# A change to a kernel

A Trainium2 kernel in Tile for eight cores. Each change is traced through the code before it is run; then its result is given, and at the end why.

## The inputs

From the reference program:

~~~python
D_MODEL = 1024
BATCH = 1
SEQ = 2048
DEPTH = 1
D_INNER = 2 * D_MODEL
GLA_WIDTH = D_INNER // 2
MLSTM_WIDTH = D_INNER - GLA_WIDTH
GLA_HEADS = 4
GLA_KEY_WIDTH = GLA_WIDTH // 2
GLA_DK = GLA_KEY_WIDTH // GLA_HEADS
GLA_DV = GLA_WIDTH // GLA_HEADS
GLA_GATE_RANK = 16
GLA_GATE_TAU = 16.0
MLSTM_HEADS = 4
MLSTM_DH = MLSTM_WIDTH // MLSTM_HEADS
QKV_BLOCK = 4
QKV_NBLOCKS = MLSTM_WIDTH // QKV_BLOCK
CONV_WIDTH = 4
CHUNK = 64
EPS = 1e-6
SPLIT_SIZES = (GLA_KEY_WIDTH, GLA_KEY_WIDTH, GLA_WIDTH, GLA_WIDTH, GLA_GATE_RANK, MLSTM_WIDTH, MLSTM_WIDTH)
PROJ_WIDTH = sum(SPLIT_SIZES)
kernel_name = "hymba_style_gla_mlstm_hybrid"
_first_inputs = setup_float32
_narrow_inputs = setup_float32
~~~

The reference program's inputs, by name, type and shape, before any split over the cores:

~~~text
x: bfloat16 [1, 2048, 1024]
norm_g: bfloat16 [1024]
w_in: bfloat16 [1024, 5136]
w_gla_gate_up: bfloat16 [16, 512]
b_gla_gate: bfloat16 [512]
gla_norm_g: bfloat16 [4, 256]
conv_w: bfloat16 [4, 1024]
conv_b: bfloat16 [1024]
w_q_m: bfloat16 [256, 4, 4]
w_k_m: bfloat16 [256, 4, 4]
w_v_m: bfloat16 [256, 4, 4]
w_igate: bfloat16 [3072, 4]
b_igate: bfloat16 [4]
w_fgate: bfloat16 [3072, 4]
b_fgate: bfloat16 [4]
mlstm_norm_g: bfloat16 [4, 256]
mlstm_skip: bfloat16 [1024]
w_out: bfloat16 [2048, 1024]
final_norm_g: bfloat16 [1024]
~~~

## The kernel

This version passes the check below. Parts that the changes do not touch are left out, as marked.

~~~python
import contextlib
import numpy as np
import concourse.bass as bass
import concourse.tile as tile
from concourse import mybir
from concourse.libnrt import (
    PhysicalAddress,
    get_dma_mask_from_physical,
    logical_to_physical_core_id,
)
BF = mybir.dt.bfloat16
F32 = mybir.dt.float32
I32 = mybir.dt.int32
ACT = mybir.ActivationFunctionType
OP = mybir.AluOpType
POOL = mybir.EngineType.Pool
GROUPS = [list(range(8))]
T = 1024
NT = 8
EPS = 1e-6
# ... lines 21 to 43 left out
def kernel(tc: tile.TileContext, ins: dict, outs: list) -> None:
# ... lines 45 to 55 left out
    with st:
        P = st.enter_context(tc.sbuf_pool(name="persist", bufs=1))
        W = st.enter_context(tc.sbuf_pool(name="work", bufs=2))
        J = st.enter_context(tc.sbuf_pool(name="junkp", bufs=1))
        F4 = st.enter_context(tc.sbuf_pool(name="f4", bufs=4))
        T2 = st.enter_context(tc.sbuf_pool(name="t2", bufs=6))
# ... lines 62 to 65 left out
        def bank(dt=F32):
            return PA.tile([128, 512 if dt == F32 else 1024], dt, tag="bank", name="bank")
        def fill(dt=F32):
            return PB.tile([128, 512 if dt == F32 else 1024], dt, tag="fill", name="fill")
# ... lines 70 to 72 left out
        xp = [X4.tile([128, 2, 1024], BF, tag="x4", name=f"x{i}") for i in range(4)]
        uT = P.tile([128, 8, T], BF, name="uT")
        wbuf = P.tile([128, 8192], BF, name="wbuf")
        yrecv = [wbuf[:].rearrange("p (r d) -> p r d", r=8), uT[:]]
        cc = st.enter_context(
            tc.collective(
                replica_groups=GROUPS,
                shared_outs=[grecv[:], recvS[:]] + [o[:] for o in orecv] + [wbuf[:], uT[:]],
# ... lines 81 to 84 left out
        sy.dma_start(out=xp[0][:, 0:1, :], in_=xv[:, 0:1, :])
        sy.dma_start(out=xp[0][:, 1:2, :], in_=xv[:, 1:2, :])
        sy.dma_start(out=xp[1][:], in_=xv[:, 2:4, :])
        ident = P.tile([128, 256], F32, name="ident")
        s.dma_start(out=ident[:], in_=common_d[:, 0:256])
        vecb = P.tile([128, 25], BF, name="vecb")
        s.dma_start(out=vecb[:, 0:8], in_=ins["norm_g"][:].rearrange("(t p) -> p t", p=128))
        halo = T2.tile([3, 1024], BF, tag="t2", name="halo")
# ... lines 93 to 95 left out
        def wload(wt, off, n):
            sy.dma_start(out=wt, in_=w_in[:, bass.ds(off, n)].rearrange("(k p) n -> p k n", p=128))
        wxm = P.tile([128, 8, 256], BF, name="wxm")
        wload(wxm[:], 3088 + h * 256, 256)
        sy.dma_start(out=xp[2][:], in_=xv[:, 4:6, :])
        sy.dma_start(out=xp[3][:], in_=xv[:, 6:8, :])
        ctab = P.tile([128, common_np.shape[1] - 256], F32, name="ctab_s")
        sy.dma_start(out=ctab[:], in_=common_d[:, 256:])
        for t in range(2):
            g.dma_start(out=vecb[:, 8 + t * 4 : 12 + t * 4],
                        in_=ins["conv_w"][:, bass.ds(h * 256 + t * 128, 128)].rearrange("k p -> p k"))
        g.dma_start(out=vecb[:, 16:18], in_=ins["conv_b"][bass.ds(h * 256, 256)].rearrange("(t p) -> p t", p=128))
# ... lines 108 to 122 left out
        for off, n, src in [
# ... lines 124 to 127 left out
        ]:
            g.dma_start(out=vecb[:, off : off + n], in_=src)
        bg = P.tile([128, 2], BF, name="bg")
        for gi, nm in enumerate(("b_igate", "b_fgate")):
            g.dma_start(out=bg[:, gi : gi + 1], in_=ins[nm][bass.ds(h, 1)].partition_broadcast(128))
        wup = P.tile([16, 128], BF, name="wup")
        g.dma_start(out=wup[:], in_=ins["w_gla_gate_up"][:, bass.ds(h * 128, 128)])
        wvr = wbuf[:, 0:2176].rearrange("p (k n) -> p k n", k=8)
        wk = wbuf[:, 2176:3200].rearrange("p (k n) -> p k n", k=8)
        wzg = wbuf[:, 3200:5248].rearrange("p (k n) -> p k n", k=8)
        wzm = wbuf[:, 5248:7296].rearrange("p (k n) -> p k n", k=8)
        v.memset(wbuf[:, 7296:8192], 0.0)
# ... lines 140 to 149 stand in the diff
        def load_wouts():
            for q in range(4):
                sy.dma_start(out=wouts[:, q * 4 : q * 4 + 4, :],
                             in_=w_out[q * 512 : (q + 1) * 512, :].rearrange("(k p) n -> p k n", p=128))
        trif = ctab[:, 0:128]
        pbias = ctab[:, 128:256]
        onesf = ctab[:, 256:384]
        cmask = ctab[0:16, 384:400]
        sel7 = ctab[0:16, 400:528]
        idf = ident[:, 0:128]
        blkf = ident[:, 128:256]
        flag = htab[:, 0:1]
        idb = P.tile([128, 128], BF, name="idb")
        v.tensor_copy(out=idb[:], in_=idf)
        trii = trif.bitcast(I32)
        epsb = P.tile([128, 1], F32, name="epsb")
        v.memset(epsb[:], EPS)
        oneb = P.tile([128, 1], F32, name="oneb")
        v.memset(oneb[:], 1.0)
        zero1 = P.tile([128, 1], F32, name="zero1")
        v.memset(zero1[:], 0.0)
        lnq = P.tile([128, 1], F32, name="lnq")
        v.memset(lnq[:], -0.5 * float(np.log(128.0)))
# ... lines 173 to 184 stand in the diff
        def rms_stats(dst, src, n, t):
            junk = J.tile([128, 1024], BF, tag=f"junk{t % 2}", name="junk")
            if t % 2 == 0:
                s.activation(junk[0:n, :], src, ACT.Square, scale=1.0 / 32, accum_out=dst)
            else:
                v.scalar_tensor_tensor(out=junk[0:n, :], in0=src, scalar=1.0 / 1024, in1=src,
# ... lines 191 to 199 stand in the diff
                for k2 in range(4):
                    for t in range(2):
                        pe.transpose(tw[kk][:, k2 * 256 + t * 128 : k2 * 256 + (t + 1) * 128],
                                     xp[p][:, t, (kk * 4 + k2) * 128 : (kk * 4 + k2 + 1) * 128], idb[:])
            return tw
        def tr_ev(p, tw):
            for k2 in range(4):
                for kk in range(2):
                    k = kk * 4 + k2
                    dst = uT[:, k, p * 256 : (p + 1) * 256]
                    src = tw[kk][:, k2 * 256 : (k2 + 1) * 256]
                    if kk == 0:
# ... lines 212 to 232 stand in the diff
                pe.matmul(bk[:], wxm[:, k, t * 128 : (t + 1) * 128], uT[:, k, n * 512 : (n + 1) * 512],
# ... lines 234 to 302 stand in the diff
        for q in range(6):
            v.tensor_tensor(
                out=bd[:, q, :].rearrange("p (n e) -> p n e", e=4),
                in0=blkf.rearrange("p (n e) -> p n e", e=4),
                in1=bd4[:, q, :].unsqueeze(1).to_broadcast([128, 32, 4]), op=OP.mult)
        def conv(n, t):
            bk = bank()
            for k in range(4):
                pe.matmul(bk[:], dg[:, t, k, :], xmT[:, t, n * 512 + k : n * 512 + k + 512],
                          start=(k == 0), stop=(k == 3))
            s.activation(cT[:, t, n * 512 : (n + 1) * 512], bk[:], ACT.Silu, bias=vec[:, 16 + t : 17 + t])
        conv(0, 0)
        conv(0, 1)
        bdt_ps = fill(BF)
        for q in range(6):
            pe.transpose(bdt_ps[:, q * 128 : (q + 1) * 128], bd[:, q, :], idb[:])
        bdt = T2.tile([128, 1024], BF, tag="t2", name="bdt")
# ... lines 320 to 325 stand in the diff
        for t in range(2):
            pe.matmul(wg_ps[:, t * 8 : t * 8 + 8], bdq(t), wg4[:, :, t, 0, :], start=True, stop=False)
            pe.matmul(wg_ps[:, t * 8 : t * 8 + 8], bdq(2 + t), wg4[:, :, t, 1, :], start=False, stop=True)
            pe.matmul(wg_ps[:, 16 + t * 8 : 24 + t * 8], bdq(4 + t), wg4[:, :, t, 2, :], start=True, stop=True)
        for t in range(2):
            pe.matmul(wg_ps[:, 128 + t * 128 : 256 + t * 128], bdq(2 + t), bdq(t), start=True, stop=True)
        wgc = P.tile([128, 32], BF, name="wgc")
        v.tensor_copy(out=wgc[:], in_=wg_ps[:, 0:32])
# ... lines 334 to 343 stand in the diff
            for t in range(2):
                pe.matmul(gsl, cT[:, t, c * 128 : (c + 1) * 128], wgc[:, t * 8 : t * 8 + 8], start=(t == 0), stop=False)
            for t in range(2):
                pe.matmul(gsl, xmT[:, t, 3 + c * 128 : 3 + (c + 1) * 128], wgc[:, 16 + t * 8 : 24 + t * 8],
                          start=False, stop=(t == 1))
        gpart = P.tile([128, 4, 2, 8, 2], F32, name="gpart")
        for a in range(2):
            v.tensor_copy(out=gpart[:, :, a, :, :],
                          in_=gps[:, 0:64].rearrange("p (c q e) -> p e c q", c=8, q=2))
        inc = cc.remote_dma_broadcast_einops(
            grecv[:], gpart[:].rearrange("p e a c q -> p (e a c q)"), remote_sem=cc.sems[0],
            rearrange="R p (S q) -> S p R q", sizes={"q": 16})
        cc.wait_inc(cc.sems[0], inc, acquire=[grecv[:]])
        vm = P.tile([128, NT, 257], BF, name="vm")
        g.memset(vm[:, :, 256:257], 1.0)
        stg = J.tile([128, 8, 128], BF, tag="junk0", name="stg")
        g.memset(stg[:], 0.0)
# ... lines 361 to 367 stand in the diff
                        in_=grecv[:].rearrange("p (e a) j -> p (a j) e", a=2),
                        axis=mybir.AxisListType.X, op=OP.add)
        ia = P.tile([128, 16], F32, name="ia")
        lm = P.tile([128, 16], F32, name="lm")
        gsv = gsum[:].rearrange("p a c q -> p (a c) q")
        v.tensor_scalar(out=lm[:], in0=gsv[:, :, 1], scalar1=bg[:, 1:2], scalar2=None, op0=OP.add)
        v.tensor_scalar(out=ia[:], in0=gsv[:, :, 0], scalar1=bg[:, 0:1], scalar2=None, op0=OP.add)
        s.activation(lm[:], lm[:], ACT.Softplus, scale=-1.0)
        v.memset(wouts[:, 0:16:4, 0:1], 0.0)
        load_wouts()
        for t in range(6, 8):
            vr_ev(t, vr_mm(t))
        def vm_step(t2):
            bk = fill()
            for t in (0, 1):
                tt = t2 * 2 + t
                for c in range(2):
                    pe.matmul(bk[:, t * 256 + c * 128 : t * 256 + (c + 1) * 128],
                              xmT[:, c, 3 + tt * 128 : 3 + (tt + 1) * 128], bd[:, 4 + c, :], start=True, stop=True)
# ... lines 387 to 393 stand in the diff
        rT = T2.tile([16, T], BF, tag="t2", name="rT")
        v.tensor_copy(out=rT[:], in_=rps[0:16, :])
        vm_step(0)
        vm_step(1)
        tot = P.tile([128, 16], F32, name="tot")
        v.tensor_copy(out=tot[:], in_=bps[:, 16:32])
        inc_ = P.tile([128, 16], F32, name="inc_")
        v.tensor_tensor_scan(out=inc_[:], data0=tot[:], data1=zero1[:].to_broadcast([128, 16]), initial=0.0,
                             op0=OP.add, op1=OP.add)
        Bt = P.tile([128, 16], F32, name="Bt")
        v.tensor_tensor(out=inc_[:], in0=inc_[:], in1=tot[:], op=OP.subtract)
        v.tensor_tensor(out=Bt[:], in0=bps[:, 0:16], in1=inc_[:], op=OP.add)
        gt = P.tile([128, 16], F32, name="gt")
        v.tensor_tensor(out=gt[:], in0=ia[:], in1=Bt[:], op=OP.add)
        L = F4.tile([128, T], F32, tag="f4", name="L")
        Sp = F4.tile([128, T], F32, tag="f4", name="Sp")
        for n in range(2):
            sl = slice(n * 512, (n + 1) * 512)
            zp = bank()
            pe.matmul(zp[:], wup[:], rT[:, sl], start=True, stop=True)
# ... lines 414 to 444 stand in the diff
        v.tensor_copy(out=gT[:], in_=gtp[0:16, 0:128])
        v.tensor_tensor_scan(out=cm[:], data0=gT[:], data1=gT[:], initial=-1e30, op0=OP.max, op1=OP.max)
        dgm = P.tile([16, 16], F32, name="dgm")
        v.tensor_scalar(out=dgm[:], in0=idf[0:16, 0:16], scalar1=cm[:, 127:128], scalar2=None, op0=OP.mult)
        cps = bank()
        pe.matmul(cps[0:16, 0:16], onesf[0:16, 0:16], dgm[:], start=True, stop=True)
        F(4)
        def scan(n):
            sl = slice(n * 512, (n + 1) * 512)
            v.tensor_tensor_scan(out=Sp[:, sl], data0=L[:, sl], data1=zero1[:].to_broadcast([128, 512]),
                                 initial=0.0 if n == 0 else Sp[:, 511:512], op0=OP.add, op1=OP.add)
        off = P.tile([16, 16], F32, name="off")
        v.tensor_tensor(out=off[:], in0=cps[0:16, 0:16], in1=cmask, op=OP.add)
        om = P.tile([16, 1], F32, name="om")
        v.tensor_reduce(out=om[:], in_=off[:], axis=mybir.AxisListType.X, op=OP.max)
        Mx = P.tile([16, 128], F32, name="Mx")
        v.tensor_scalar(out=Mx[:], in0=cm[:], scalar1=om[:], scalar2=0.0, op0=OP.max, op1=OP.max)
        mtp = bank()
        pe.transpose(mtp[:, 0:16], Mx[:], idf[0:16, 0:16])
        pe.matmul(mtp[:, 16:17], sel7, Mx[:, 127:128], start=True, stop=True)
        mb = [bank(), bank()]
        for c in range(8):
# ... lines 467 to 473 stand in the diff
            s.copy(nM[:, n * 4 : n * 4 + 4, :].rearrange("p c t -> p (c t)"), mb[n][:])
        F(8)
        mt = P.tile([128, 16], F32, name="mt")
        v.tensor_tensor(out=mt[:], in0=mtp[:, 0:16], in1=Bt[:], op=OP.subtract)
        Mp = P.tile([128, 9], F32, name="Mp")
        v.tensor_scalar(out=Mp[:, 0:1], in0=mtp[:, 16:17], scalar1=flag, scalar2=None, op0=OP.mult)
        Sp3 = Sp[:].rearrange("p (c t) -> p c t", t=128)
        rf = P.tile([128, 9], F32, name="rf")
        v.tensor_copy(out=rf[:, 0:8], in_=Sp3[:, :, 63])
        v.tensor_copy(out=rf[:, 8:9], in_=Sp[:, T - 1 : T])
        eg2 = P.tile([128, 16], F32, name="eg2")
        v.tensor_tensor(out=eg2[:, 0:8], in0=rf[:, 0:8], in1=rf[:, 1:9], op=OP.subtract)
        v.tensor_scalar(out=eg2[:, 8:16], in0=rf[:, 0:8], scalar1=-1.0, scalar2=None, op0=OP.mult)
# ... lines 487 to 493 stand in the diff
        injg = eg2[:, 8:16]
        v.tensor_copy(out=Mp[:, 1:9], in_=nM[:, :, 127])
        def own(name, src):
            d = P.tile([128, 8], F32, name=name + "d")
            o = P.tile([128, 8], F32, name=name)
            v.tensor_tensor(out=d[:], in0=src[:, 8:16], in1=src[:, 0:8], op=OP.subtract)
            v.scalar_tensor_tensor(out=o[:], in0=d[:], scalar=flag, in1=src[:, 0:8], op0=OP.mult, op1=OP.add)
            return o
# ... lines 502 to 504 left out
        v.tensor_tensor(out=mex[:, 0, :], in0=gow[:], in1=Mp[:, 1:9], op=OP.subtract)
        v.tensor_tensor(out=mex[:, 1, :], in0=Mp[:, 0:8], in1=Mp[:, 1:9], op=OP.subtract)
        v.tensor_scalar(out=mex[:, 2, :], in0=mow[:], scalar1=-2.0,
                        scalar2=float(np.log(EPS)), op0=OP.mult, op1=OP.add)
        s.activation(mex[:], mex[:], ACT.Exp)
        wkx = mex[:, 0, :]
        dec = mex[:, 1, :]
        enm = mex[:, 2, :]
# ... lines 513 to 520 stand in the diff
        F(4)
        kps = bank(BF)
        for c in range(8):
            pe.transpose(kps[:, c * 128 : (c + 1) * 128], kg[:, c * 128 : (c + 1) * 128], idb[:])
        s.copy(ktk[:], kps[:])
        Q = P.tile([128, 2, 256], F32, name="Q")
        Rb = P.tile([128, 8, 256], BF, name="Rb")
        sendS = P.tile([128, 770], BF, name="sendS")
        C = P.tile([128, 2, 2, 257], F32, name="C")
        Cb = P.tile([128, 8, 2, 257], BF, name="Cb")
        def km_step(c):
            bk = bank()
            for d in range(2):
                pe.matmul(bk[:, d * 128 : (d + 1) * 128], cT[:, d, c * 128 : (c + 1) * 128], kq[:, d, :],
                          start=True, stop=True)
            km = W.tile([128, 256], BF, tag="km", name="km")
            s.activation(km[:], bk[:, 0:256], ACT.Copy, scale=wkx[:, c : c + 1])
# ... lines 538 to 544 stand in the diff
                v.scalar_tensor_tensor(out=Q[:, c % 2, :], in0=Q[:, (c - 1) % 2, :], scalar=eg[:, c - 1 : c],
                                       in1=bk[:, 0:256], op0=OP.mult, op1=OP.add)
            s.activation(Rb[:, c + 1, :] if c < 7 else sendS[:, 0:256], Q[:, c % 2, :], ACT.Copy,
                         scale=eg[:, c : c + 1])
        def ml_state(c, km):
            for d in range(2):
                bk = bank()
                pe.matmul(bk[:, 0:257], km[:, d * 128 : (d + 1) * 128], vm[:, c, :], start=True, stop=True)
                nx = (c + 1) % 2
                if c == 0:
                    v.tensor_copy(out=C[:, nx, d, :], in_=bk[:, 0:257])
                else:
                    dst = C[:, nx, d, :] if c < 7 else sendS[:, 256 + d * 257 : 256 + (d + 1) * 257]
                    v.scalar_tensor_tensor(out=dst, in0=C[:, c % 2, d, :], scalar=dec[:, c : c + 1],
                                           in1=bk[:, 0:257], op0=OP.mult, op1=OP.add)
                if c < 7:
                    if d == 0:
                        g.tensor_copy(out=Cb[:, c + 1, d, :], in_=C[:, nx, d, :])
                    else:
                        s.copy(Cb[:, c + 1, d, :], C[:, nx, d, :])
        kmT = X4.tile([128, 2, T], BF, tag="x4", name="kmT")
        def kmT_step(j):
            d, n = j // 2, j % 2
            tw = bank()
            pe.matmul(tw[:], kq[:, d, :], cT[:, d, n * 512 : (n + 1) * 512], start=True, stop=True)
            s.copy(kmT[:, d, n * 512 : (n + 1) * 512], tw[:])
        qe = T2.tile([128, T], BF, tag="t2", name="qe")
        wib = T2.tile([128, T], BF, tag="t2", name="wib")
        wib2 = T2.tile([128, T], BF, tag="t2", name="wib2")
        qgi = T2.tile([128, T], BF, tag="t2", name="qgi")
        E = F4.tile([128, 8, 128], F32, tag="f4", name="E")
        Eb = J.tile([128, 8, 128], BF, tag="junk1", name="Eb")
        qg = P.tile([128, T], BF, name="qg")
        qw = X4.tile([128, 2, T], BF, tag="x4", name="qw")
        qwi = X4.tile([128, 2, T], BF, tag="x4", name="qwi")
        def loop_extra(c):
            if c == 0:
                s.activation(wib[:], wi[:].rearrange("p c t -> p (c t)"), ACT.Exp, scale=-1.0)
            elif c == 2:
                s.activation(wib2[:], nM[:].rearrange("p c t -> p (c t)"), ACT.Exp, scale=-1.0, bias=Mp[:, 0:1])
            elif c == 4:
                s.activation(qe[:], df[:], ACT.Exp, scale=-1.0 / 16, bias=lnq[:])
            elif c == 6:
                s.activation(Eb[:], E[:], ACT.Exp, scale=-1.0)
            if c in (1, 2):
                g.tensor_tensor(out=qw[:, c - 1, :], in0=cT[:, c - 1, :], in1=wib[:], op=OP.mult)
            if c in (4, 5):
                g.tensor_tensor(out=qwi[:, c - 4, :], in0=cT[:, c - 4, :], in1=wib2[:], op=OP.mult)
# ... lines 593 to 595 left out
            if c == 5:
                v.tensor_tensor(out=qg[:], in0=qraw[:], in1=qe[:], op=OP.mult)
            if c >= 6:
                for q in range(4 * (c - 6), 4 * (c - 6) + 4):
                    v.tensor_scalar(out=qgi[:, q * 128 : (q + 1) * 128], in0=qg[:, q * 128 : (q + 1) * 128],
                                    scalar1=injg[:, q : q + 1], scalar2=None, op0=OP.mult)
        kms = km_step(0)
        F(4)
# ... lines 604 to 610 stand in the diff
                kmT_step(c)
            if len(state["pend"]) > 1 or c % 2 == 1:
                if state["pend"]:
                    ev_one()
            F(2)
            loop_extra(c)
        rs = cc.sems[1]
        for arm in tc.SwitchCoreId([POOL], n=512):
            ph = logical_to_physical_core_id((arm.logical ^ 1) % 128, arm.node_id_4, trn_type="TRN2")
            pa = PhysicalAddress.from_phys(ph)
            cc.remote_dma(recvS[:], sendS[:], remote_sem=rs, pid=pa.pnc, routing_id=arm.pa.rid,
                          dma_engine_mask=0xFFFF)
        cc.wait_inc(rs, 16, acquire=[recvS[:]])
        while state["pend"]:
            ev_one()
        def silu_z(c, n):
            sl = slice(n * 512, (n + 1) * 512)
            s.activation(szT[:, c : c + 2, sl], szT[:, c : c + 2, sl], ACT.Silu)
        xres = P.tile([128, 2, 1024], BF, name="xres")
        for r in range(2):
            for a in range(2):
                sy.dma_start(out=xres[a * 64 : (a + 1) * 64, r, :],
                             in_=x[bass.ds(pid * 64 + (a * 1024 + r * 512), 64), :])
        ini = P.tile([128, 770], BF, name="ini")
# ... lines 635 to 637 left out
        PO = st.enter_context(tc.psum_pool(name="po", bufs=4))
        PC = st.enter_context(tc.psum_pool(name="pc", bufs=1))
        oT = [T2.tile([128, 2, 512], BF, tag="t2", name=f"oT{r}") for r in range(4)]
        def fill2():
            return PC.tile([128, 512], F32, tag="acc", name="accf")
        yout = [None, None]
        state["fill"] = fill2
        def cs(c):
            return slice(c * 128, (c + 1) * 128)
        def spair():
            return PZ.tile([128, 2, 128], F32, tag="sp", name="sp")
        def gla_a(pr):
            c0 = pr * 2
            sp = spair()
            for i in range(2):
                pe.matmul(sp[:, i, :], kg[:, cs(c0 + i)], qg[:, cs(c0 + i)], start=True, stop=True)
            v.copy_predicated(out=stg[:, c0 : c0 + 2, :], mask=trii.unsqueeze(1).to_broadcast([128, 2, 128]),
                              data=sp[:])
            return None
        def gla_b(pr, sm):
            c0 = pr * 2
# ... lines 659 to 665 stand in the diff
            return [og[:, 0:256], og[:, 256:512]]
        def gla_q(pr, views):
            ss = W.tile([128, 2], F32, tag="ssg", name="ssg")
            for i in range(2):
                j1 = W.tile([128, 256], BF, tag="j1", name="j1")
# ... lines 671 to 677 stand in the diff
                s.activation(on[:, i, :], views[i][:, 0:256], ACT.Copy, scale=ss[:, i : i + 1])
            return on
        def tr_step(on):
            tp = PT.tile([128, 512], BF, tag="tp", name="tp")
            for e in range(2):
                for i in range(2):
                    pe.transpose(tp[:, (e * 2 + i) * 128 : (e * 2 + i + 1) * 128], on[:, i, e * 128 : (e + 1) * 128], idb[:])
            return tp
        def gla_c(pr, tp):
            c0 = pr * 2
            r, o2 = pr // 2, (pr % 2) * 256
            for e in range(2):
                v.scalar_tensor_tensor(out=oT[r][:, e, o2 : o2 + 256], in0=tp[:, e * 256 : (e + 1) * 256],
                                       scalar=vec[:, 22 + e : 23 + e], in1=szT[:, e, c0 * 128 : c0 * 128 + 256],
                                       op0=OP.mult, op1=OP.mult)
            if pr % 2 == 1:
                exchange(r)
        def ml_a(pr):
            c0 = pr * 2
            sp = spair()
            for i in range(2):
                for d in range(2):
                    pe.matmul(sp[:, i, :], kmT[:, d, cs(c0 + i)], cT[:, d, cs(c0 + i)], start=(d == 0), stop=(d == 1))
            sm = W.tile([128, 2, 128], BF, tag="sm", name="sm")
            v.tensor_tensor(out=sm[:], in0=sp[:], in1=Eb[:, c0 : c0 + 2, :], op=OP.mult)
            return sm
        def ml_b(pr, sm):
            c0 = pr * 2
            views = []
            for i in range(2):
                c = c0 + i
                omm = PO.tile([128, 512], F32, tag="o", name="om")
# ... lines 710 to 716 left out
                views.append(omm)
            return views
        def ml_q(pr, views):
            ss = W.tile([128, 2], F32, tag="ssm", name="ssm")
            dn = W.tile([128, 2], F32, tag="dn", name="dn")
            for i in range(2):
                s.activation(dn[:, i : i + 1], views[i][:, 256:257], ACT.Square, scale=float(EPS ** 0.5))
                j1 = W.tile([128, 256], BF, tag="j1", name="j1")
                s.activation(j1[:], views[i][:, 0:256], ACT.Square, scale=1.0 / 16, accum_out=ss[:, i : i + 1])
            return ss, dn
        def ml_r(pr, ss, dn):
            c0 = pr * 2
            for i in range(2):
                v.scalar_tensor_tensor(out=ss[:, i : i + 1], in0=dn[:, i : i + 1], scalar=enm[:, c0 + i : c0 + i + 1],
                                       in1=ss[:, i : i + 1], op0=OP.max, op1=OP.add)
            rsq(ss[:])
        def ml_c(pr, tp):
            c0 = pr * 2
            r, o2 = pr // 2, (pr % 2) * 256
            tmp = W.tile([128, 2, 256], BF, tag="tmp", name="tmp")
            tsl = slice(c0 * 128, c0 * 128 + 256)
            for e in range(2):
                v.scalar_tensor_tensor(out=tmp[:, e, :], in0=tp[:, e * 256 : (e + 1) * 256],
                                       scalar=vec[:, 20 + e : 21 + e], in1=sc[:, e, tsl], op0=OP.mult, op1=OP.add)
            v.tensor_tensor(out=oT[2 + r][:, :, o2 : o2 + 256], in0=tmp[:], in1=szT[:, 2:4, tsl], op=OP.mult)
            if pr % 2 == 1:
                exchange(2 + r)
        def exchange(q):
            rs = cc.sems[2 + q]
# ... lines 746 to 789 stand in the diff
            rs = cc.sems[6 + r]
            for arm in tc.SwitchCoreId([POOL], n=512):
                rk = arm.logical % 8
                b0 = arm.logical - rk
                phs = [logical_to_physical_core_id((b0 + i) % 128, arm.node_id_4, trn_type="TRN2") for i in range(8)]
                masks = [get_dma_mask_from_physical(phs[i], phs[0]) for i in range(8)]
                if rk == 0:
                    cc.wait_inc(rs, sum(bin(m).count("1") for m in masks[1:]), acquire=[yrecv[r]])
                else:
                    pa = PhysicalAddress.from_phys(phs[0])
                    cc.remote_dma(yrecv[r][:, rk, :], yo[:], remote_sem=rs, pid=pa.pnc,
                                  routing_id=arm.pa.rid, dma_engine_mask=masks[rk])
# ... lines 802 to 826 left out
        v.tensor_scalar(out=ini[:], in0=recvS[:], scalar1=flag, scalar2=None, op0=OP.mult)
        silu_z(0, 0)
        B(0)
        Rr(0)
        for u in range(NU):
            on = on_step(vs[u], qs[u][0])
            if u + 1 < NU:
                B(u + 1)
            if u + 2 < NU:
                A(u + 2)
            if u + 1 < NU:
                Rr(u + 1)
# ... lines 839 to 867 stand in the diff
            sync = P.tile([1, 2], BF, name="sync")
            sy.dma_start(out=sync[:], in_=orecv[3][0:1, 0, 0, 0:2])
            store(0)
            own_rows(1)
            store(1)
        man.__exit__(None, None, None)
~~~

## The check

Each version is built for the chip and then run in the instruction-level simulator with its race detector on. The run must end, and the outputs must be finite and agree with the reference within bounds. A version can fail by a data race, a semaphore race, a deadlock, NaN or inf, wrong values, a read of memory that it has not written, or a refusal by the build. The simulator fills memory that was never written with NaN and refuses most reads of bytes that still belong to an earlier tile. Tile gives a tile its slot at its first write; tiles of one tag take their slots in the order in which the code first writes them, while other ready work may be reordered; a deadlock over slots is found when the kernel is built.

## Change 1, to the kernel above

~~~diff
--- before.py
+++ after.py
@@ -140,10 +140,10 @@
         wq = T2.tile([128, 8, 128], BF, tag="t2", name="wq")
         wload(wvr[:, :, 256:272], 3072, 16)
         wload(wvr[:, :, 0:256], 1024 + h * 256, 256)
+        wload(wq[:], h * 128, 128)
         wload(wk, 512 + h * 128, 128)
         wload(wzg, 2048 + h * 256, 256)
         wload(wzm, 4112 + h * 256, 256)
-        wload(wq[:], h * 128, 128)
         wouts = P.tile([128, 16, 1024], BF, name="wouts")
         fg = P.tile([128, 1024], BF, name="fg")
         sy.dma_start(out=fg[:], in_=ins["final_norm_g"][:].partition_broadcast(128))
@@ -173,12 +173,9 @@
         nhalf = P.tile([128, 4], F32, name="nhalf")
         v.memset(nhalf[:], -0.5)
         warm = P.tile([128, 1], F32, name="warm")
-        s.activation(warm[:], oneb[:], ACT.Silu)
+        s.activation(warm[:], oneb[:], ACT.Sqrt)
         vec = P.tile([128, 25], F32, name="vec")
         v.tensor_copy(out=vec[:, 0:8], in_=vecb[:, 0:8])
-        g.tensor_copy(out=vec[:, 18:25], in_=vecb[:, 18:25])
-        nbg = P.tile([128, 1], F32, name="nbg")
-        g.tensor_scalar(out=nbg[:], in0=vecb[:, 24:25], scalar1=-1.0, scalar2=None, op0=OP.mult)
         ssq = P.tile([128, 9], F32, name="ssq")
         rstd = P.tile([128, 9], F32, name="rstd")
         hT = P.tile([128, 8, 3], BF, name="hT")
@@ -191,9 +188,9 @@
                                        op0=OP.mult, op1=OP.mult, accum_out=dst)
         def rsq(d):
             g.tensor_tensor(out=d, in0=d, in1=nhalf[0 : d.shape[0], 0 : d.shape[1]], op=OP.pow)
-        def rstd_of(dst, src):
-            v.tensor_scalar(out=dst, in0=src, scalar1=EPS, scalar2=None, op0=OP.add)
-            rsq(dst)
+        def rstd_of(dst, src, n=128):
+            s.activation(dst, src, ACT.Sqrt, bias=epsb[0:n, :])
+            v.reciprocal(out=dst, in_=dst)
         def transposes(p):
             tw = [fill(BF), fill(BF)]
             for kk in range(2):
@@ -212,21 +209,16 @@
                         s.activation(dst, src, ACT.Copy, scale=vec[:, k : k + 1])
                     else:
                         v.tensor_scalar(out=dst, in0=src, scalar1=vec[:, k : k + 1], scalar2=None, op0=OP.mult)
-        rB = P.tile([128, T], F32, name="rB")
         xmT = P.tile([128, 2, 3 + T], BF, name="xmT")
         cT = P.tile([128, 2, T], BF, name="cT")
         def stats(p):
             for t in (2 * p, 2 * p + 1):
                 rms_stats(ssq[:, t : t + 1], xp[p][:, t % 2, :], 128, t)
-        def rstds(n):
-            sl = slice(n * 4, n * 4 + 4)
-            rstd_of(rstd[:, sl], ssq[:, sl])
-        def rows(n):
-            bk = bank()
-            for t in range(4):
-                pe.matmul(bk[:, t * 128 : (t + 1) * 128],
-                          rstd[:, n * 4 + t : n * 4 + t + 1].to_broadcast([128, 128]), idf, start=True, stop=True)
-            s.copy(rB[:, n * 512 : (n + 1) * 512], bk[:])
+        def norm_x(p):
+            rstd_of(rstd[:, 2 * p : 2 * p + 2], ssq[:, 2 * p : 2 * p + 2])
+            for t in range(2):
+                v.tensor_scalar(out=xp[p][:, t, :], in0=xp[p][:, t, :], scalar1=rstd[:, 2 * p + t : 2 * p + t + 1],
+                                scalar2=None, op0=OP.mult)
         def xm_mm(n, t):
             bk = bank()
             for k in range(8):
@@ -234,69 +226,104 @@
                           start=(k == 0), stop=(k == 7))
             return bk
         def xm_ev(n, t, bk):
-            v.tensor_tensor(out=xmT[:, t, 3 + n * 512 : 3 + (n + 1) * 512], in0=bk[:],
-                            in1=rB[:, n * 512 : (n + 1) * 512], op=OP.mult)
+            dst = xmT[:, t, 3 + n * 512 : 3 + (n + 1) * 512]
+            if t == 0:
+                s.copy(dst, bk[:])
+            else:
+                v.tensor_copy(out=dst, in_=bk[:])
         man = tc.manual_schedule(engines={mybir.EngineType.PE, mybir.EngineType.Activation, mybir.EngineType.DVE, POOL})
         man.__enter__()
         hn = T2.tile([3, 1024], BF, tag="t2", name="hn")
+        stats(0)
+        norm_x(0)
+        stats(1)
+        t0 = transposes(0)
+        norm_x(1)
+        tr_ev(0, t0)
+        t1 = transposes(1)
         rms_stats(ssq[0:3, 8:9], halo[:], 3, 0)
-        rstd_of(rstd[0:3, 8:9], ssq[0:3, 8:9])
+        rstd_of(rstd[0:3, 8:9], ssq[0:3, 8:9], 3)
+        stats(2)
+        norm_x(2)
+        tr_ev(1, t1)
         v.tensor_scalar(out=hn[:], in0=halo[:], scalar1=rstd[0:3, 8:9], scalar2=flag[0:3, :],
                         op0=OP.mult, op1=OP.mult)
-        t0 = transposes(0)
-        t1 = transposes(1)
-        tr_ev(0, t0)
-        stats(0)
-        tr_ev(1, t1)
         b00 = xm_mm(0, 0)
         t2 = transposes(2)
+        stats(3)
+        norm_x(3)
+        tr_ev(2, t2)
+        b01 = xm_mm(0, 1)
         t3 = transposes(3)
-        tr_ev(2, t2)
-        stats(1)
-        tr_ev(3, t3)
         hb = bank(BF)
         for k in range(8):
             pe.transpose(hb[:, k * 4 : k * 4 + 3], hn[:, k * 128 : (k + 1) * 128], idb[0:3, 0:3])
+        xm_ev(0, 0, b00)
+        tr_ev(3, t3)
         v.tensor_tensor(out=hT[:], in0=hb[:, 0:32].rearrange("p (k c) -> p k c", c=4)[:, :, 0:3],
                         in1=vec[:, 0:8].unsqueeze(2).to_broadcast([128, 8, 3]), op=OP.mult)
-        b01 = xm_mm(0, 1)
-        rstds(0)
-        rows(0)
-        stats(2)
+        xm_ev(0, 1, b01)
         hps = bank()
         for t in range(2):
             for k in range(8):
                 pe.matmul(hps[:, t * 4 : t * 4 + 3], wxm[:, k, t * 128 : (t + 1) * 128], hT[:, k, :],
                           start=(k == 0), stop=(k == 7))
-        xm_ev(0, 0, b00)
-        xm_ev(0, 1, b01)
         v.tensor_copy(out=xmT[:, :, 0:3], in_=hps[:, 0:8].rearrange("p (t c) -> p t c", c=4)[:, :, 0:3])
-        stats(3)
-        vg = P.tile([128, NT, 256], BF, name="vg")
-        rtok = P.tile([128, NT, 16], BF, name="rtok")
+        vg = P.tile([128, NT, 272], BF, name="vg")
         def vr_mm(t):
             tw = fill()
             for k in range(8):
                 pe.matmul(tw[:, 0:272], uT[:, k, t * 128 : (t + 1) * 128], wvr[:, k, :], start=(k == 0), stop=(k == 7))
             return tw
         def vr_ev(t, tw):
-            rs_ = rstd[:, t : t + 1]
             if t % 2 == 0:
-                s.activation(rtok[:, t, :], tw[:, 256:272], ACT.Copy, scale=rs_)
-                s.activation(vg[:, t, :], tw[:, 0:256], ACT.Copy, scale=rs_)
+                s.copy(vg[:, t, :], tw[:, 0:272])
             else:
-                v.tensor_scalar(out=rtok[:, t, :], in0=tw[:, 256:272], scalar1=rs_, scalar2=None, op0=OP.mult)
-                v.tensor_scalar(out=vg[:, t, :], in0=tw[:, 0:256], scalar1=rs_, scalar2=None, op0=OP.mult)
-        b0 = xm_mm(1, 0)
-        rstds(1)
-        rows(1)
-        b1 = xm_mm(1, 1)
+                v.tensor_copy(out=vg[:, t, :], in_=tw[:, 0:272])
+        qraw = T2.tile([128, T], BF, tag="t2", name="qraw")
+        ke = T2.tile([128, T], BF, tag="t2", name="ke")
+        kg = P.tile([128, T], BF, name="kg")
+        szT = P.tile([128, 4, T], BF, name="szT")
+        items = [(wq[:], 0, "q", qraw[:], n) for n in range(2)] + [(wk, 0, "k", kg[:], n) for n in range(2)]
+        for n in range(2):
+            items += [(wzg if c < 2 else wzm, (c % 2) * 128, "z" if n == 0 or c < 2 else "s", szT[:, c, :], n)
+                      for c in range(4)]
+        state = {"i": 0, "k": 0, "bk": None, "pend": [], "fill": fill, "ev": 0}
+        def ev_one():
+            bk, kind, dst, n = state["pend"].pop(0)
+            sl = slice(n * 512, (n + 1) * 512)
+            if kind == "k":
+                v.tensor_tensor(out=dst[:, sl], in0=bk[:], in1=ke[:, sl], op=OP.mult)
+            elif kind == "s":
+                s.activation(dst[:, sl], bk[:], ACT.Silu)
+            else:
+                state["ev"] += 1
+                if state["ev"] % 2:
+                    s.copy(dst[:, sl], bk[:])
+                else:
+                    v.tensor_copy(out=dst[:, sl], in_=bk[:])
+        def F(m):
+            while m > 0 and state["i"] < len(items):
+                wt, col, kind, dst, n = items[state["i"]]
+                if state["k"] == 0:
+                    state["bk"] = state["fill"]()
+                k = state["k"]
+                pe.matmul(state["bk"][:], wt[:, k, col : col + 128], uT[:, k, n * 512 : (n + 1) * 512],
+                          start=(k == 0), stop=(k == 7))
+                state["k"] += 1
+                m -= 1
+                if state["k"] == 8:
+                    state["pend"].append((state["bk"], kind, dst, n))
+                    state["k"] = 0
+                    state["i"] += 1
         v.tensor_copy(out=vec[:, 8:18], in_=vecb[:, 8:18])
         dg = P.tile([128, 2, 4, 128], BF, name="dg")
         for t in range(2):
             for k in range(4):
                 v.tensor_scalar(out=dg[:, t, k, :], in0=idb[:], scalar1=vec[:, 8 + t * 4 + k : 9 + t * 4 + k],
                                 scalar2=None, op0=OP.mult)
+        b0 = xm_mm(1, 0)
+        b1 = xm_mm(1, 1)
         xm_ev(1, 0, b0)
         xm_ev(1, 1, b1)
         bd = P.tile([128, 6, 128], BF, name="bd")
@@ -320,6 +347,10 @@
         v.tensor_copy(out=bdt[:, 0:768], in_=bdt_ps[:, 0:768])
         conv(1, 0)
         conv(1, 1)
+        F(8)
+        v.tensor_copy(out=vec[:, 18:25], in_=vecb[:, 18:25])
+        nbg = P.tile([128, 1], F32, name="nbg")
+        v.tensor_scalar(out=nbg[:], in0=vecb[:, 24:25], scalar1=-1.0, scalar2=None, op0=OP.mult)
         def bdq(q):
             return bdt[:, q * 128 : (q + 1) * 128]
         wg_ps = fill()
@@ -334,10 +365,9 @@
         kq = P.tile([128, 2, 128], BF, name="kq")
         v.tensor_scalar(out=kq[:].rearrange("p t c -> p (t c)"), in0=wg_ps[:, 128:384], scalar1=1.0 / 16,
                         scalar2=None, op0=OP.mult)
-        tw0 = vr_mm(0)
-        vr_ev(0, tw0)
-        tw1 = vr_mm(1)
-        vr_ev(1, tw1)
+        F(8)
+        ev_one()
+        ev_one()
         gps = bank()
         for c in range(NT):
             gsl = gps[:, c * 8 : c * 8 + 8]
@@ -361,7 +391,7 @@
         sc = X4.tile([128, 2, T], BF, tag="x4", name="sc")
         for c in range(2):
             g.tensor_scalar(out=sc[:, c, :], in0=cT[:, c, :], scalar1=vec[:, 18 + c : 19 + c], scalar2=None, op0=OP.mult)
-        for t in range(2, 6):
+        for t in range(6):
             vr_ev(t, vr_mm(t))
         gsum = P.tile([128, 2, 8, 2], F32, name="gsum")
         v.tensor_reduce(out=gsum[:].rearrange("p a c q -> p (a c q)"),
@@ -387,7 +417,7 @@
             s.copy(vm[:, t2 * 2 : t2 * 2 + 2, 0:256], bk[:].rearrange("p (t e) -> p t e", t=2))
         rps = bank(BF)
         for t in range(NT):
-            pe.transpose(rps[0:16, t * 128 : (t + 1) * 128], rtok[:, t, :], idb[:])
+            pe.transpose(rps[0:16, t * 128 : (t + 1) * 128], vg[:, t, 256:272], idb[:])
         bps = bank()
         pe.matmul(bps[:, 0:16], trif, lm[:], start=True, stop=True)
         pe.matmul(bps[:, 16:32], onesf, lm[:], start=True, stop=True)
@@ -414,31 +444,6 @@
             s.activation(L[:, sl], zp[:], ACT.Softplus, scale=-1.0, bias=nbg[:])
         gtp = bank()
         pe.transpose(gtp[0:16, 0:128], gt[:], idf)
-        kraw = T2.tile([128, T], BF, tag="t2", name="kraw")
-        qraw = T2.tile([128, T], BF, tag="t2", name="qraw")
-        szT = P.tile([128, 4, T], BF, name="szT")
-        items = [(wk, 0, kraw[:], n) for n in range(2)] + [(wq[:], 0, qraw[:], n) for n in range(2)]
-        for n in range(2):
-            items += [(wzg if c < 2 else wzm, (c % 2) * 128, szT[:, c, :], n) for c in range(4)]
-        state = {"i": 0, "k": 0, "bk": None, "pend": [], "fill": fill}
-        def ev_one():
-            bk, dst, n = state["pend"].pop(0)
-            sl = slice(n * 512, (n + 1) * 512)
-            v.tensor_tensor(out=dst[:, sl], in0=bk[:], in1=rB[:, sl], op=OP.mult)
-        def F(m):
-            while m > 0 and state["i"] < len(items):
-                wt, col, dst, n = items[state["i"]]
-                if state["k"] == 0:
-                    state["bk"] = state["fill"]()
-                k = state["k"]
-                pe.matmul(state["bk"][:], wt[:, k, col : col + 128], uT[:, k, n * 512 : (n + 1) * 512],
-                          start=(k == 0), stop=(k == 7))
-                state["k"] += 1
-                m -= 1
-                if state["k"] == 8:
-                    state["pend"].append((state["bk"], dst, n))
-                    state["k"] = 0
-                    state["i"] += 1
         F(8)
         cm = P.tile([16, 128], F32, name="cm")
         gT = P.tile([16, 128], F32, name="gT")
@@ -467,7 +472,6 @@
             pe.matmul(mb[c // 4][:, (c % 4) * 128 : (c % 4 + 1) * 128],
                       htab[0:16, 1 + c : 2 + c].to_broadcast([16, 128]), Mx[:], start=True, stop=True)
         scan(0)
-        ev_one()
         scan(1)
         nM = F4.tile([128, 8, 128], F32, tag="f4", name="nM")
         for n in range(2):
@@ -487,7 +491,6 @@
         df = F4.tile([128, T], F32, tag="f4", name="df")
         v.tensor_tensor(out=df[:].rearrange("p (c t) -> p c t", t=128), in0=Sp3,
                         in1=rf[:, 0:8].unsqueeze(2).to_broadcast([128, 8, 128]), op=OP.subtract)
-        ke = T2.tile([128, T], BF, tag="t2", name="ke")
         s.activation(ke[:], df[:], ACT.Exp, scale=1.0 / 16)
         s.activation(eg2[:], eg2[:], ACT.Exp, scale=1.0 / 16)
         eg = eg2[:, 0:8]
@@ -513,8 +516,7 @@
         wi = F4.tile([128, 8, 128], F32, tag="f4", name="wi")
         g.tensor_tensor(out=wi[:], in0=nM[:], in1=Mp[:, 0:8].unsqueeze(2).to_broadcast([128, 8, 128]), op=OP.subtract)
         ev_one()
-        kg = P.tile([128, T], BF, name="kg")
-        v.tensor_tensor(out=kg[:], in0=kraw[:], in1=ke[:], op=OP.mult)
+        ev_one()
         ktk = T2.tile([128, T], BF, tag="t2", name="ktk")
         vm_step(2)
         vm_step(3)
@@ -538,7 +540,7 @@
             return km
         def gla_state(c):
             bk = bank()
-            pe.matmul(bk[:, 0:256], ktk[:, c * 128 : (c + 1) * 128], vg[:, c, :], start=True, stop=True)
+            pe.matmul(bk[:, 0:256], ktk[:, c * 128 : (c + 1) * 128], vg[:, c, 0:256], start=True, stop=True)
             if c == 0:
                 v.tensor_copy(out=Q[:, 0, :], in_=bk[:, 0:256])
             else:
@@ -604,7 +606,7 @@
         for c in range(8):
             gla_state(c)
             nkm = km_step(c + 1) if c < 7 else None
-            F(3 if c < 4 else 2)
+            F(2)
             ml_state(c, kms)
             kms = nkm
             if c < 4:
@@ -659,7 +661,7 @@
             og = PO.tile([128, 512], F32, tag="o", name="og")
             for i in range(2):
                 o_ = og[:, i * 256 : (i + 1) * 256]
-                pe.matmul(o_, stg[:, c0 + i, :], vg[:, c0 + i, :], start=True, stop=False)
+                pe.matmul(o_, stg[:, c0 + i, :], vg[:, c0 + i, 0:256], start=True, stop=False)
                 if c0 + i:
                     pe.matmul(o_, qg[:, cs(c0 + i)], Rb[:, c0 + i, :], start=False, stop=False)
                 pe.matmul(o_, qgi[:, cs(c0 + i)], ini[:, 0:256], start=False, stop=True)
@@ -671,7 +673,8 @@
                 s.activation(j1[:], views[i], ACT.Square, scale=1.0 / 16, accum_out=ss[:, i : i + 1])
             return ss, None
         def gla_r(pr, ss, dn):
-            rstd_of(ss[:], ss[:])
+            v.tensor_scalar(out=ss[:], in0=ss[:], scalar1=EPS, scalar2=None, op0=OP.add)
+            rsq(ss[:])
         def on_step(views, ss):
             on = W.tile([128, 2, 256], BF, tag="on", name="on")
             for i in range(2):
@@ -746,44 +749,38 @@
             inc = cc.remote_dma_broadcast_einops(
                 orecv[q][:], oT[q][:], remote_sem=rs, rearrange="R p c (S t) -> S p c R t", sizes={"t": 64})
             cc.wait_inc(rs, inc, acquire=[orecv[q][:]])
-        def outmm(q, n, late):
-            if late:
-                acc = PO.tile([128, 512], F32, tag="o", name="acco")
-            else:
-                acc = PC.tile([128, 512], F32, tag="acc", name="acc")
+        def part(acc, q, n, start, stop):
             for hh in range(4):
                 for c in range(2):
                     row = (q // 2) * 8 + hh * 2 + c
                     pe.matmul(acc[:], orecv[q][:, c, 2 * hh : 2 * hh + 2, :].rearrange("p a t -> p (a t)"),
                               wouts[:, row, n * 512 : (n + 1) * 512],
-                              start=(hh == 0 and c == 0), stop=(hh == 3 and c == 1))
-            return acc
-        yacc, yy, ysv = [None, None], [None, None], [None, None]
+                              start=(start and hh == 0 and c == 0), stop=(stop and hh == 3 and c == 1))
+        accs, yf, ysv = {}, [None, None], [None, None]
         def outg(r, n, late=False):
+            if late:
+                accs[r, n] = PO.tile([128, 512], F32, tag="o", name="acco")
+            else:
+                accs[r, n] = PC.tile([128, 512], F32, tag="acc", name="acc")
+            part(accs[r, n], r, n, True, False)
+            pe.matmul(accs[r, n][:], idb[:], xres[:, r, n * 512 : (n + 1) * 512], start=False, stop=False)
+        def outm(r, n):
             if n == 0:
-                yacc[r] = F4.tile([128, 1024], F32, tag="f4", name=f"yacc{r}")
-            acc = outmm(r, n, late)
-            v.tensor_tensor(out=yacc[r][:, n * 512 : (n + 1) * 512], in0=acc[:],
-                            in1=xres[:, r, n * 512 : (n + 1) * 512], op=OP.add)
-        def outm(r, n, late=False):
-            if n == 0:
-                yy[r] = F4.tile([128, 1024], F32, tag="f4", name=f"y{r}")
+                yf[r] = F4.tile([128, 1024], F32, tag="f4", name=f"yf{r}")
                 ysv[r] = P.tile([128, 4], F32, name=f"ys{r}")
-            y, ys = yy[r], ysv[r]
             sl = slice(n * 512, (n + 1) * 512)
-            acc = outmm(2 + r, n, late)
-            v.tensor_tensor(out=y[:, sl], in0=acc[:], in1=yacc[r][:, sl], op=OP.add)
+            acc = accs[r, n]
+            part(acc, 2 + r, n, False, True)
             jj = W.tile([128, 512], BF, tag="jj", name="jj")
-            s.activation(jj[:], y[:, sl], ACT.Square, scale=1.0 / 32, accum_out=ys[:, n : n + 1])
-            eng = g if n == 0 else v
-            eng.tensor_tensor(out=yacc[r][:, sl], in0=y[:, sl], in1=fg[:, sl], op=OP.mult)
+            s.activation(jj[:], acc[:], ACT.Square, scale=1.0 / 32, accum_out=ysv[r][:, n : n + 1])
+            v.tensor_tensor(out=yf[r][:, sl], in0=acc[:], in1=fg[:, sl], op=OP.mult)
         def outn(r):
             ys = ysv[r]
             yo = T2.tile([128, 1024], BF, tag="t2", name=f"yout{r}")
             v.scalar_tensor_tensor(out=ys[:, 2:3], in0=ys[:, 0:1], scalar=EPS, in1=ys[:, 1:2], op0=OP.add, op1=OP.add)
             g.tensor_tensor(out=ys[:, 3:4], in0=ys[:, 2:3], in1=nhalf[:, 0:1], op=OP.pow)
-            s.activation(yo[:, 0:512], yacc[r][:, 0:512], ACT.Copy, scale=ys[:, 3:4])
-            v.tensor_scalar(out=yo[:, 512:1024], in0=yacc[r][:, 512:1024], scalar1=ys[:, 3:4], scalar2=None, op0=OP.mult)
+            s.activation(yo[:, 0:512], yf[r][:, 0:512], ACT.Copy, scale=ys[:, 3:4])
+            v.tensor_scalar(out=yo[:, 512:1024], in0=yf[r][:, 512:1024], scalar1=ys[:, 3:4], scalar2=None, op0=OP.mult)
             yout[r] = yo
         def gather(r):
             yo = yout[r]
@@ -839,29 +836,23 @@
             tp = tr_step(on)
             k, p = units[u]
             (gla_c if k == "g" else ml_c)(p, tp)
-            if u < 4:
+            if u < 2:
                 F(8)
                 ev_one()
             if u == 0:
                 silu_z(2, 0)
             if u == 2:
                 silu_z(0, 1)
-            if u == 4:
-                silu_z(2, 1)
-            if u == 4:
-                outg(0, 0)
-            if u == 5:
-                outg(0, 1)
-            if u == 6:
-                outm(0, 0)
-        outm(0, 1)
+            if u in (5, 6):
+                outg(0, u - 5)
+                outm(0, u - 5)
         outn(0)
+        gather(0)
         outg(1, 0, True)
         outg(1, 1, True)
-        outm(1, 0, True)
-        outm(1, 1, True)
+        outm(1, 0)
+        outm(1, 1)
         outn(1)
-        gather(0)
         gather(1)
         with tc.manual_schedule(engines={mybir.EngineType.SP}):
             own_rows(0)
~~~

### Trace

1. Hunks, in the diff's order.
- The `wq` load moves ahead of `wk` (tag `t2`).
- `warm` uses Sqrt, and the writes of `vec[:, 18:25]` and `nbg` move later, onto DVE.
- `rstd_of` becomes ACT Sqrt plus DVE reciprocal, with `epsb[0:n, :]`.
- `rB`, `rows` and `rstds` go, and `norm_x` scales `xp` in place.
- The startup order of transposes, stats and `xm_mm` changes, and `xm_ev` becomes a plain copy.
- `vg` widens to 272 and absorbs `rtok`.
- `items`, `ev_one` and `F` move up with kinds q/k/z/s, and `kraw` goes.
- New `F(8)` calls follow conv and `kq`, and the `ev_one` calls move.
- The state loop's `F(3 if c < 4 else 2)` becomes `F(2)`.
- `gla_r` keeps the pow form.
- The output sum stays in PSUM (`accs`, `part`), with `xres` added through `idb`.
- In the unit loop, `u < 4` becomes `u < 2` and `silu_z(2, 1)` goes. `gather(0)` moves before `outg(1, 0, True)`.

2. Normalisation. Does anything read raw x after `norm_x`? `stats(p)` precedes `norm_x(p)`, and `transposes(p)` follows it. The residual uses `xres`, loaded separately. In-place `v.tensor_scalar` has identical input and output addresses, so it is not the shifted overlap the VectorE page warns of. `norm_g` is still applied in `tr_ev` through `vec[:, k]`. `epsb` is set before `stats(0)`. For the halo, `epsb[0:3, :]` matches `rstd[0:3, 8:9]`. Sqrt and reciprocal give 1/sqrt(ms+EPS), as before.

3. Startup on PE: t0, t1, b00, t2, b01, t3, hb, hps, b0, b1. b00 reads `uT[:, k, 0:512]`, written by `tr_ev(0)` and `tr_ev(1)`, both earlier on ACT and DVE. hb needs `hn`, which DVE writes before `tr_ev(2)`. hps needs `hT`, on DVE after `tr_ev(3)`, which needs only t3. No evacuation waits on a later PE instruction, so no cycle forms here whatever the buffer count.

4. `vec` and `nbg`: conv reads `vec[:, 16 + t]`, filled by the 8:18 copy. `sc` reads 18 and 19, and L reads `nbg`, both after the new DVE writes. `rps` reads `vg[:, t, 256:272]`: `vr_ev` for t = 0..5 and then 6, 7 writes all 272 columns. State and output matmuls take 0:256, width 256.

5. Tag `t2`, six slots: halo, wq, hn, bdt, qraw, rT, then ke and ktk. By ke, halo, hn, bdt and wq have had their last readers (q items are matmuls 1 to 16). In the loop qraw, ktk, wib, wib2, qe and qgi are live, while ke ended with the two k evacuations. That is six, so it fits.

6. Kind "k" evacuation: pend before the two adjacent `ev_one()` calls. `F(8)` after gtp completes item 2. `F(4)` half-fills item 3. The next `F(8)` completes item 3 and half-fills item 4. Pend is [k0, k1], both popped after the Exp that writes `ke`. `kg` is therefore full before `kps`.

7. Is the F budget still exact? There are 2 + 2 + 8 = 12 items of 8 matmuls, 96 in all. In the version before: 8+4+8+4+4 = 28 ahead of the loop. The loop gives 4*3 + 4*2 + 8*2 = 36, so 64, which is item 8 with k = 0. `u < 4` gives 32 more, so 96 exactly.

8. The changed version: 8+8 (new) +8+4+8+4+4 = 44. The loop now gives 8*2 + 8*2 = 32, so 76. At c = 0 it goes 44 to 48 (item 5 done). At c = 3 it stands at 60 (item 7 half). At c = 7 it stands at 76 = 9*8 + 4. So item 9, `szT[:, 1, :]` with n = 1, has k = 4 and its accumulator open. `while state["pend"]: ev_one()` drains only completed items, 0 to 8.

9. What holds item 9's first four products? `state["bk"]` came from the old `fill()` pool. The code then opens `PO` (4 banks), `PC` (1), and uses PZ and PT, at least 7 banks. `PA` and `PB`, behind `bank` and `fill`, take at least one bank each, so the old pools cannot coexist with these in 8 banks and must have been closed. The closing line is in lines left out. `state["fill"] = fill2` acts only when k == 0, so item 9 continues in the old tile. The old version stood on an item boundary here. Now the `F(8)` at u = 0 writes k = 4..7 with `start=False` into a bank handed to a new tile, and `ev_one` reads it. Depending on how the builder treats the closed pool, this is a read of another tile's bytes, a wait cycle or a refusal.

10. The end of the budget. u = 0: 76 to 84, item 9 completes and is popped, item 10 is half. u = 1: 84 to 92, item 10 completes and is popped, item 11 has k = 4. `if u < 2` ends the calls. 92 is 4 short of 96, and pops total 11 of 12. Item 11 is `(wzm, 128, "s", szT[:, 3, :], 1)`, so `szT[:, 3, 512:1024]` has no writer.

11. Who reads it? `ml_c` has `in1=szT[:, 2:4, tsl]`, where `tsl` reaches 512 and above for pr = 2, 3. The removed `silu_z(2, 1)` would not have filled it either. The memory was never written, so `ml_c` would read unwritten bytes. Could lines 802 to 826 hold an F? Those lines are not printed. A lone F(4) there would complete item 11, but three completed items would still meet only two pops.

12. Output sum: `outg` opens with `start=True`, adds `xres` through `idb` with `start=False`, and `outm` closes with `stop=True` in the same bank. The single `acc` slot is freed by `outm(0, 0)` before `outg(0, 1)` at u = 6. Late tiles use two of the four `PO` slots. `yf` is written before `outn`. ACT and DVE reading one bank are different engines, serialised by the framework.

13. `gather(0)` earlier: a sender reaches it after `outn(0)`, which needs every core's exchanges 0 and 2. Rank 0's wait on Pool depends on nothing that rank 0 issues later, so no hang is seen.

14. Weighing. The arithmetic, vector order and `t2` slots hold. The F budget does not: item 9 straddles the PSUM pool change, and item 11 is neither finished nor evacuated, which leaves a quarter of the last gate block unwritten on every schedule. The forecast is a read of unwritten or foreign bytes; a build-time slot cycle over item 9's old bank is the runner-up.

Verdict before the run: it reads memory that it has not written, or goes out of bounds (chance of passing: 6 in 100).

### Result

The version deadlocked.

~~~text
concourse.bass_interp.DeadlockException: Deadlock detected!
Core 0, ins I-1561, BassTilePoolBoundary (release boundary of pool pb) from kernel.py::637 deadlocked waiting for instruction I-1633, InstMatmult from kernel.py::311 to complete in instruction I-1561
Core 0, ins I-1561, BassTilePoolBoundary (release boundary of pool pb) from kernel.py::637 deadlocked waiting for instruction I-1634, InstMatmult from kernel.py::311 to complete in instruction I-1561
Core 0, ins I-1561, BassTilePoolBoundary (release boundary of pool pb) from kernel.py::637 deadlocked waiting for instruction I-1642, InstTensorCopy from kernel.py::304 to complete in instruction I-1561
Core 0, ins I-1569, BassTilePoolBoundary (alloc boundary of pool po) from kernel.py::640 deadlocked waiting for instruction I-1561, BassTilePoolBoundary (release boundary of pool pb) from kernel.py::637 to complete in instruction I-1569
Core 0, ins I-1572, BassTilePoolBoundary (alloc boundary of pool pc) from kernel.py::641 deadlocked waiting for instruction I-1561, BassTilePoolBoundary (release boundary of pool pb) from kernel.py::637 to complete in instruction I-1572
Core 0, ins I-1590, InstMatmult from kernel.py::664 deadlocked waiting for instruction I-1569, BassTilePoolBoundary (alloc boundary of pool po) from kernel.py::640 to complete in instruction I-1590
Core 0, ins I-1591, InstM
~~~

## Trying a fix

Steps 8 to 11: pool `pb`'s release (I-1561) waits for item 9's later `F(8)` matmuls (I-1633, I-1634) and `tensor_copy` (I-1642), behind `po`'s boundary I-1569; the message is cut. The loop's `F(2)` set it off: restoring its four matmuls reaches 80 and cures item 11.

~~~diff
--- before.py
+++ after.py
@@ -607,5 +607,5 @@
             gla_state(c)
             nkm = km_step(c + 1) if c < 7 else None
-            F(2)
+            F(3 if c < 4 else 2)
             ml_state(c, kms)
             kms = nkm
~~~

The loop now issues 36 matmuls, so 44 becomes 80, and item 9 is drained before the pools change. Two `F(8)` calls finish items 10 and 11, each popped at once. At most two pending tiles and one open tile share `fill`, as at c = 1 before. The remaining risk is the new output order, whose waits the deadlock hid; the printed lines show no cycle there. Chance of passing: 85 in 100.

The patched version passed the check.

The pass confirms that with 36 matmuls in the loop no old tile stays open and items 10 and 11 are finished; the patched version was not run on a chip. The patch cures the fault. It gives up the thinner first `F(2)` of the loop, one line of the change; `F(4)` just ahead of `while state["pend"]:` should supply the same four matmuls. The other hunks were not tested alone.

## Why change 1 failed

The message shows the rule: a pool's release boundary waits for every access to its tiles, and by default the alloc boundary of a later pool on its bytes waits for that release. Under `manual_schedule` PE keeps the code's order, so the old tile's last matmuls sat behind the `stg` matmul into `og`, which needs `po`; its caller is likely `B(0)`. Before the change the count at the pool change was 28 + 36 = 64, an item boundary.

On a chip. The build stops while the instructions are being ordered, so no program exists and nothing reaches a chip.

The trace in hindsight. Step 8's count was right, and step 9 found the tile that straddles the pool change. Step 9 then stopped at "a read of another tile's bytes, a wait cycle or a refusal" without following the PE order. The printed code has `manual_schedule` over PE, and `B(0)` stands before the `F(8)` at u = 0. The body of `B` is not printed, but `gla_b` takes its `og` tile from `PO`, and `B(0)` is the likely caller. Step 9's statement that `F(8)` writes into a bank handed to a new tile is also false: the new pool's alloc boundary waits for the old pool's release, so the bank is never handed over.

Step 14 ranked the unwritten `szT[:, 3, 512:1024]` first as certain "on every schedule". It could only be met by a program that had been built, while the check text says that a deadlock over slots is found at build.

That second fault, item 11 left at k = 4, follows from the printed calls but never showed in a run. The patched version does not have it: the four added matmuls bring the total to 96, and the two pops take items 10 and 11.

Step 13 also speaks of rank 0's wait on Pool. As written, `cc.wait_inc` executes no wait on Pool: it declares the count, and later accesses to the buffer in `acquire=` wait for it. This did not bear on the failure.

Step 3's last sentence is false as well. `xm_ev(0, 1, b01)` stands on DVE behind the write of `hT`, and that write waits for the `hb` transposes, which PE issues after b01. With a single `bank` slot, `hb` would in turn wait for that evacuation, so the order is not safe whatever the buffer count. This did not bear on the failure either: the patched version keeps this order and passed.

To carry over. When a change alters the counts of filler matmuls spread over a kernel, compute the running total at each PSUM pool change. If a tile of the old pool is still open there, check in the fixed engine order whether its remaining accesses sit behind an instruction that needs the new pool.
